# Hybrid attention, recurrence and pooling block with gated feed-forward layer

A Trainium2 kernel in raw Bass, and a series of changes to it. Each change is traced through the code, then its result is given.

The kernel works through the sequence of 2048 tokens in four blocks of 512, and the queues `sp`, `pool`, `pe`, `act` and `dve` each run their own loop over `b`. Operands of the large products are split into a high and a low f32r part, and `pe` accumulates three of the four partial products in the banks of `ps`. The attention section goes through eight values of `x_`: `dve` masks the scores into `SM` and takes maxima into `st`, `act` takes exponentials, `pool` multiplies by the reciprocal of the denominator, `pe` transposes into banks 4 and 5, and `act` and `dve` split the result into `PT` for the product with the values. The recurrent branch is collected in `O`, normalised through `oss` and gated by `GT` in the same stretch of code. Named semaphores with counts per block order the engines, and `Steps` makes an engine wait for its own earlier instruction.

## The inputs

The reference program's inputs, by name, type and shape:

~~~text
x: float32 [1, 2048, 1024]
c: float32 [1, 1024]
w_ada: float32 [1, 1024, 6144]
b_ada: float32 [1, 6144]
g_pre_mix: float32 [1, 1024]
g_post_mix: float32 [1, 1024]
w_in: float32 [1, 1024, 2048]
hg_lb_logits: float32 [1, 256]
hg_norm: float32 [1, 64]
pool_w: float32 [1, 4, 64, 64]
pool_scale: float32 [1, 256]
attn_sinks: float32 [1, 8]
w_out: float32 [1, 1024, 1024]
g_pre_ffn: float32 [1, 1024]
g_post_ffn: float32 [1, 1024]
w_up: float32 [1, 1024, 5632]
conv_w: float32 [1, 3, 5632]
conv_b: float32 [1, 5632]
w_down: float32 [1, 2816, 1024]
~~~

## The kernel

This version passes the check below. Parts that the changes do not touch are left out, as marked.

~~~python
import concourse.bass as bass
from concourse import mybir
from contextlib import ExitStack
P = 128
D = 1024
S = 2048
BT = 512
NB = S // BT
TT = BT // P
KD = D // P
DIN = 2048
FF = 2816
NFF = FF // P
FH = (8, 8, 6)
J0 = (0, 8, 16)
HH, HD = 4, 64
CH = 64
NC = BT // CH
AH, AD = 8, 64
WIN = 128
NEG = -3.0e38
EPS = 1e-6
LEVELS = (32, 16, 8, 4, 2, 1)
E_ = 16 + BT
UK = 8
RING = 4
IN_PAIRS = (2, 0, 4, 14, 10, 12, 8, 6)
U_IN, U_OUT = 16, 8
U_UP = tuple(2 * n for n in FH)
OFF_OUT = U_IN
OFF_UP = tuple(U_IN + U_OUT + sum(U_UP[:f]) + KD * f for f in range(3))
OFF_DN = tuple(OFF_UP[f] + U_UP[f] for f in range(3))
UNITS = OFF_DN[2] + KD
OUT_K = ((2, 3), (0, 1), (4, 5), (6, 7))
DN_K = (((0, 1), (2, 3), (4, 5), (6, 7)),) * 2 + (((0, 1), (2,), (3, 4), (5,)),)
E_IN = U_IN - 4
E_DN0 = E_IN + U_UP[0]
E_UP = (E_IN, E_DN0 + 2 * TT, E_DN0 + 2 * TT + U_UP[1])
EVACS = E_UP[2] + U_UP[2]
ADA_SLOTS = 3
ADA_LOADS = 6 * D // 512
ACT_STEPS, DVE_STEPS, UP_STEPS, POOL_STEPS = 28, 103, 16, 19
def place(u):
    for off, kts in ((OFF_OUT, OUT_K),) + tuple(zip(OFF_DN, DN_K)):
        if off <= u < off + 8:
            ks, pair = kts[u % 4], kts[u % 4] + kts[u % 4 ^ 1]
            return False, (min(ks) - min(pair)) * 512, len(ks) * 512
    return True, (u % 2) * P, P
class Steps:
    def __init__(self, eng, sem, base=0):
        self.eng, self.sem, self.base, self.n = eng, sem, base, 0
    def __call__(self, ins):
        self.n += 1
        ins.then_inc(self.sem, 1)
        self.eng.wait_ge(self.sem, self.base + self.n)
def hymba_block(nc, x, c, w_ada, b_ada, g_pre_mix, g_post_mix, w_in, hg_norm, pool_w, pool_scale,
# ... lines 57 to 59 left out
    ALU = mybir.AluOpType
    ACT = mybir.ActivationFunctionType
    AX = mybir.AxisListType.X
# ... lines 63 to 71 left out
    with ctx:
        def sb(name, shape, dt=fp32, at=ctx):
            return at.enter_context(nc.sbuf_tensor(name, shape, dt))
        def sem(name):
            return ctx.enter_context(nc.semaphore(name))
# ... lines 77 to 82 left out
        XT = sb("XT", [P, TT, D], fp32, res)
        res.close()
        att = ExitStack()
        AQ = sb("AQ", [P, AH, BT], f32r, att)
        att.close()
        dg = ExitStack()
        DG = sb("DG", [P, 16, P], fp32, dg)
# ... lines 90 to 92 left out
        G = sb("G", [P, 2, D])
# ... lines 94 to 98 left out
        VT = sb("VT", [P, 90])
        CW = sb("CW", [P, 4, 2 * NFF])
        MOD = sb("MOD", [P, 48])
        AB = sb("AB", [P, 2, 2, KD])
        GC = sb("GC", [P, 2, KD])
# ... lines 104 to 108 left out
        PW = sb("PW", [P, 2, 2, P], f32r)
# ... lines 110 to 118 left out
        VA = sb("VA", [P, 2, TT + 1, P], f32r)
        PVc = sb("PVc", [P, 2, 16])
        SS = sb("SS", [P, NC + 1, 2, HD])
        EB = sb("EB", [P, 2, NC])
# ... lines 123 to 125 left out
        XN = sb("XN", [P, TT, D], fp32, nrm)
        nrm.close()
        mix = ExitStack()
        def mb(name, shape, dt=fp32):
            return sb(name, shape, dt, mix)
        GT = mb("GT", [P, TT, 256])
        KDT = mb("KDT", [P, TT, 256])
        O = mb("O", [P, TT, 256])
        R = mb("R", [P, 2, BT])
        fst = ExitStack()
        F = sb("F", [P, 2, BT], fp32, fst)
        fst.close()
        PV = mb("PV", [P, 2, 16 + BT])
        Q = mb("Q", [P, 2, BT])
        K = mb("K", [P, 2, BT])
        B = mb("B", [P, 2, BT])
        A = mb("A", [P, TT, HH, P])
        VH = mb("VH", [P, TT, 256])
        T1 = mb("T1", [P, 2, BT])
        T2 = mb("T2", [P, 2, BT])
        QE = mb("QE", [P, 2, BT])
        early = ExitStack()
        UT = sb("UT", [P, 3, BT], fp32, early)
        KG = sb("KG", [P, 2, BT], fp32, early)
        ZB = sb("ZB", [P, 2, 2 * BT], fp32, early)
        ZR = sb("ZR", [P, 2, 2 * TT, P], fp32, early)
        early.close()
        late = ExitStack()
        SM = sb("SM", [P, 3, 4, 2 * WIN], fp32, late)
        PT = sb("PT", [P, 2, 2, 4, P], f32r, late)
# ... lines 156 to 158 left out
        def fb(name, shape, dt=fp32):
            return sb(name, shape, dt, ffn)
        XN_ = fb("XN_place", [P, TT, D])
        pTh = fb("pTh", [P, FH[0], BT], f32r)
        pTl = fb("pTl", [P, FH[0], BT], f32r)
        Y = fb("Y", [P, TT, D])
# ... lines 165 to 169 left out
        XN__ = sb("XN_place2", [P, TT, D], fp32, pre)
        stage = sb("stage", [P, 3, P], fp32, pre)
        PW32 = sb("PW32", [P, 2, 64], fp32, pre)
        AW = sb("AW", [P, ADA_SLOTS, KD, 512], fp32, pre)
        AA = sb("AA", [P, ADA_SLOTS, 512], fp32, pre)
        pre.close()
        ps = ctx.enter_context(nc.psum_tensor("ps", [P, 8, 512], fp32))
        names = """ada0 ada1 ada2 ada_sum ada_steps ab_ready next_loaded next_sq next_r raw0 raw1 w_hi w_lo unit_done ada_mm params const_ready stage_tr stage_taken cact_ready mod_ready dg_ready
          g_mm g_taken x_loaded out_stored prep_r xn_ready prep_tr t32_ready t32_split acc_taken softplus logk k_ready qk_ready
          b_ready q_softplus q_sub q_exp q_ready bexp qe_ready kdd kdexp kd_ready lev_sub lev_exp z_ready level_mm level_taken
          tok_tr tok_taken dstate_mm state_ready pool_ready pool_mm hgo_mm hgo_taken oss_ready or_ready g_softplus g_sub g_exp o_ready hgt_tr
          q_hi q_lo k_hi k_lo va_hi va_lo att_hi att_lo rden p_norm s_mm masked probs es_ready p_tr pt_hi pt_lo pv_mm tile_done half_ready premul fin_r fin_done conv_done gelu_done
          prod_ready ph_ready p_ready y_added act_steps dve_steps dve_up act_ada pool_steps pe_fence dve_fence""".split()
        s = {n: sem(n) for n in names}
        def split_place(u):
            chan, start, n = place(u)
            q = (u // 2) % 2
            if chan:
                return raw[:, q, :, start:start + n], wh[:, u % RING, :, :], wl[:, u % RING, :, :]
            return (raw[:, q, :, :].rearrange("p k n -> p (k n)")[:, start:start + n],
                    *(w[:, u % RING, :, :].rearrange("p k n -> p (k n)")[:, 0:n] for w in (wh, wl)))
        def odd_high(x_):
            return K[0:64, x_ % 2, 0:256].bitcast(f32r).rearrange("p (j q) -> p j q", j=2)
        val32 = O[:].rearrange("p t n -> p (t n)")[:, 0:BT]
        block = ctx.enter_context(nc.Block())
        @block.sync
        def _(sp):
            def rows(dst, p0, src, n):
                sp.dma_start(stage[p0:p0 + n, dst, :], src.rearrange("l (r q) -> (l r) q", q=P)).then_inc(s["params"], 16)
            rows(0, 0, b_ada, 48)
            rows(0, 48, g_pre_mix, 8)
# ... lines 201 to 207 left out
            rows(2, 44, conv_b, 44)
            sp.dma_start(sink[:], attn_sinks.to_broadcast([P, AH])).then_inc(s["params"], 16)
            sp.dma_start(hn[:], hg_norm.to_broadcast([P, HD])).then_inc(s["params"], 16)
            for a in range(2):
                sp.dma_start(PW32[64 * a:64 * a + 64, :, :],
                             pool_w[0, a::2, :, :].rearrange("g c d -> c g d")).then_inc(s["params"], 16)
            def load(slot, src, kt):
                sp.dma_start(raw[:, slot, 0:kt, :], src).then_inc(s[f"raw{slot}"], 16)
            for q in range(ADA_SLOTS):
                sp.dma_start(AW[:, q, :, :], w_ada_d[:, :, q * 512:q * 512 + 512]).then_inc(s[f"ada{q}"], 16)
# ... lines 218 to 228 left out
                def load_pair(base, q, src, kt):
                    sp.wait_ge(s["w_lo"], base + 2 * (q - 1))
                    load(q % 2, src, kt)
                def load_half(base, q, w, k0, kt, n):
                    sp.wait_ge(s["w_lo"], base + 2 * (q - 1))
                    sp.dma_start(raw[:, q % 2, :, :].rearrange("p k n -> p (k n)")[:, 0:kt * 512]
                                 .rearrange("p (k n) -> p k n", n=512), w[:, k0:k0 + kt, n * 512:n * 512 + 512])\
                      .then_inc(s[f"raw{q % 2}"], 16)
# ... lines 237 to 262 left out
        def _(pool):
# ... lines 264 to 301 left out
            def low(base, u):
                src, hi, lo = split_place(u)
                pool.wait_ge(s["w_hi"], base + (u + 1))
                pool.tensor_tensor(lo, src, hi.bitcast(fp32), ALU.subtract).then_inc(s["w_lo"], 1)
# ... lines 306 to 308 left out
            with pool.Fori(0, NB) as b:
                ub_, eb_ = b * UNITS, b * EVACS
                def refill(base, u):
                    pool.wait_ge(s["unit_done"], base + (u - RING + 1))
                    low(base, u)
                for u in range(RING, OFF_OUT + RING):
                    refill(ub_, u)
                    if u == 13:
                        pool.wait_ge(s["va_hi"], b + 1)
                        pool.tensor_tensor(VA[:, 1, 1:, :].rearrange("p t n -> p (t n)"), val32,
                                           VA[:, 0, 1:, :].rearrange("p t n -> p (t n)").bitcast(fp32),
                                           ALU.subtract).then_inc(s["va_lo"], 1)
                def over_denominator(x_):
                    v = x_ % 3
                    pool.wait_ge(s["rden"], b * 8 + x_ + 1)
                    pool.tensor_tensor(SM[:, v, :, :], SM[:, v, :, :],
                                       st[:, 5, v, :].unsqueeze(2).to_broadcast([P, 4, 2 * WIN]), ALU.mult)\
                        .then_inc(s["p_norm"], 1)
# ... lines 327 to 333 left out
                WA, WB = (y[:].rearrange("p a n -> p (a n)")[:, 0:E_] for y in (O, T1))
# ... lines 335 to 345 left out
                        step(pool.tensor_tensor(R[r, a, :], y[r, 16:], invw[r, a:a + 1].to_broadcast([64, BT]), ALU.mult))
                step(pool.tensor_tensor(R[:], R[:], PV[:, :, 16:], ALU.subtract))
                step(pool.tensor_tensor(hTh[:, 0:2, :], R[:], ones[:, 0:1].unsqueeze(2).to_broadcast([P, 2, BT]), ALU.mult))
                step(pool.tensor_tensor(hTl[:, 0:2, :], R[:], hTh[:, 0:2, :].bitcast(fp32), ALU.subtract))
                step(pool.tensor_tensor(corr[:], one, one, ALU.mult))
                pool.tensor_tensor(PVc[:], PV[:, :, BT:BT + 16], one, ALU.mult).then_inc(s["pool_ready"], 1)
                assert step.n == POOL_STEPS, step.n
                for x_ in range(1, 8):
                    over_denominator(x_)
                for u in range(OFF_OUT + RING, OFF_UP[0]):
                    refill(ub_, u)
                for f in range(3):
                    with pool.Fori(0, FH[f] // 2) as i:
                        for u in range(4):
                            refill(ub_ + i * 4, OFF_UP[f] + u)
                    for u in range(KD):
# ... lines 362 to 365 left out
        def _(pe):
            mm, tr = nc.tensor.matmul, nc.tensor.transpose
            def fenced(sem_, value):
                pe.wait_ge(sem_, value)
                pe.sem_inc(s["pe_fence"], 1)
# ... lines 371 to 400 left out
            with pe.Fori(0, NB) as b:
                ub_, eb_, tb = b * UNITS, b * EVACS, b * 20 + 8
                def weights(base, u):
                    pe.wait_ge(s["w_hi"], base + (u + 1))
                    pe.wait_ge(s["w_lo"], base + (u + 1))
# ... lines 406 to 414 left out
                def product_tm(u, n, ks, ph, hi, lo, first, last, bank_free=None):
                    flat = lambda w, j: w[:, u % RING, :, :].rearrange("p k n -> p (k n)")[:, j * 512:j * 512 + 512]
                    for t in range(TT):
                        if bank_free:
                            pe.wait_ge(s[bank_free[0]], bank_free[1] + t)
                        for j, k in enumerate(ks):
                            h, l = (y[:, k, t * P:t * P + P] for y in (hi, lo))
                            f, e = first and j == 0, last and j == len(ks) - 1
                            mm(ps[:, 4 * n + t, :], h, flat(wh, j), start=f, stop=False)
                            mm(ps[:, 4 * n + t, :], l, flat(wh, j), start=False, stop=False)
                            ins = mm(ps[:, 4 * n + t, :], h, flat(wl, j), start=False, stop=e)
                        if last and t < TT - 1:
                            ins.then_inc(s["tile_done"], 1)
                    ins.then_inc(s["unit_done"], 1)
# ... lines 429 to 435 left out
                def transposed(k, bank, tiles):
                    for t in tiles:
                        ins = tr(ps[:, bank, t * P:t * P + P], XN[:, t, k * P:k * P + P], ident[:])
                    return ins
# ... lines 440 to 447 left out
                def two_tiles(buf, a0, g):
                    return lambda i: buf[:, a0 + i % 2, (2 * g + i // 2) * P:(2 * g + i // 2) * P + P]
# ... lines 450 to 549 left out
                for x_ in range(8):
# ... lines 551 to 554 left out
                    if x_:
                        pe.wait_ge(s["pt_lo"], b * 16 + 2 * x_)
                    if x_ == 1:
                        pe.wait_ge(s["hgo_taken"], b * 2 + 2)
                    for g in range(2):
                        for n in range(4):
                            ins = tr(ps[:, 4 + g, n * P:n * P + P],
                                     SM[:, x_ % 3, n, g * P:g * P + P], ident[:])
                        ins.then_inc(s["p_tr"], 1)
                    if x_ != 1 and x_ + 3 < 8:
                        scores(x_ + 3)
                    if x_ == 0:
                        pe.wait_ge(s["pt_lo"], b * 16 + 2)
                        pe.wait_ge(s["qe_ready"], b + 1)
                        recurrence()
                        pe.wait_ge(s["t32_ready"], tb + 2)
                        pe.wait_ge(s["va_lo"], b + 1)
                    if x_ >= 2:
                        pe.wait_ge(s["att_lo"], b * 16 + 2 * (x_ - 1))
                    for g in range(2):
                        pe.wait_ge(s["pt_lo"], b * 16 + (2 * x_ + g + 1))
                        dst = ps[0:64, 6 + x_ % 2, :]
                        p_ = [PT[:, i, g].rearrange("p n q -> p (n q)") for i in range(2)]
# ... lines 578 to 580 left out
                        ins = mm(dst, v_[0], p_[1], start=False, stop=(g == 1))
                    ins.then_inc(s["pv_mm"], 1)
                def out_unit(u):
                    i = u % 4
                    weights(ub_, OFF_OUT + u)
                    if u < 2:
                        pe.wait_ge(s["t32_split"], tb + 2 * (i + 1))
                    elif u < 4:
                        pe.wait_ge(s["att_lo"], b * 16 + 2 * (5 + i))
                    product_tm(OFF_OUT + u, u // 4, OUT_K[i], 0, hTh, hTl, i == 0, i == 3,
                               None)
                pe.wait_ge(s["pt_lo"], b * 16 + 16)
                pe.wait_ge(s["o_ready"], b + 1)
                for a in range(2):
                    for t in range(TT):
                        ins = tr(ps[:, 4 + a, t * P:t * P + P], O[:, t, a * P:a * P + P], ident[:])
                    ins.then_inc(s["hgt_tr"], 1)
                pe.wait_ge(s["masked"], b * 8 + 8)
                out_unit(0)
# ... lines 600 to 648 left out
        def _(act):
            act.preload_act_table_set("natural_log_exp_and_others")
            def high(u):
                src, hi, _ = split_place(u)
                act.activation(hi, src, ACT.Copy).then_inc(s["w_hi"], 1)
            act.wait_ge(s["stage_taken"], 1)
            act.activation(cact[:], VT[:, 82:90], ACT.Exp, scale=-1.0).then_inc(s["act_ada"], 1)
            def next_square(t):
                act.activation(T32[:].rearrange("p a n -> p (a n)"), XN[:, t, :], ACT.Square,
                               accum_out=ss[:, 0, t:t + 1]).then_inc(s["next_sq"], 1)
            def next_inv_rms(count):
                act.wait_ge(s["next_sq"], count)
                act.activation(ss[:, 0, :], ss[:, 0, :], ACT.Ln, scale=1.0 / D, bias=eps[:]).then_inc(s["next_sq"], 1)
                act.wait_ge(s["next_sq"], count + 1)
                act.activation(rs[:, 0, :], ss[:, 0, :], ACT.Exp, scale=-0.5).then_inc(s["next_r"], 1)
            act.wait_ge(s["next_loaded"], 16)
            for t in range(TT):
                if t:
                    act.wait_ge(s["next_sq"], t)
                next_square(t)
            next_inv_rms(TT)
            for u in range(RING):
                act.wait_ge(s[f"raw{u // 2}"], 16)
                high(u)
            act.wait_ge(s["ab_ready"], 1)
            for k in range(KD):
                act.wait_ge(s["prep_tr"], k + 1)
                if k >= 2:
                    act.wait_ge(s["t32_split"], k - 1)
                act.activation(T32[:, k % 2, :], ps[:, 4 + k % 4, :], ACT.Identity, scale=AB[:, 0, 0, k:k + 1],
                               bias=AB[:, 0, 1, k:k + 1]).then_inc(s["t32_ready"], 1)
            for i in range(4):
                act.wait_ge(s["g_mm"], i + 1)
                act.activation(G[:, i // 2, (i % 2) * 512:(i % 2) * 512 + 512], ps[:, 4 + i, :], ACT.Copy)\
                   .then_inc(s["g_taken"], 1)
            with act.Fori(0, NB) as b:
                ub_, eb_, tb = b * UNITS, b * EVACS, b * 20 + 8
                step = Steps(act, s["act_steps"], b * ACT_STEPS)
                def refill(base, u, n=None):
                    act.wait_ge(s["unit_done"], base + (u - RING + 1))
                    act.wait_ge(s[f"raw{(u // 2) % 2}"], base * 4 + 16 * (1 + u // 4))
                    high(u if n is None else n)
                def tile_done(ph, n, t):
                    if t < TT - 1:
                        act.wait_ge(s["tile_done"], b * 24 + (6 * ph + 3 * n + t + 1))
                    else:
                        off = (OFF_OUT,) + OFF_DN
                        act.wait_ge(s["unit_done"], ub_ + (off[ph] + 4 * n + 4))
                def inv_rms(z, t, width, src, junk, signal):
                    step(act.activation(junk, src, ACT.Square, accum_out=ss[:, z, t:t + 1]))
                    step(act.activation(ss[:, z, t:t + 1], ss[:, z, t:t + 1], ACT.Ln, scale=1.0 / width, bias=eps[:]))
                    act.activation(rs[:, z, t:t + 1], ss[:, z, t:t + 1], ACT.Exp, scale=-0.5).then_inc(s[signal], 1)
                def to32(q, src, scale=None, bias=None):
                    act.wait_ge(s["t32_split"], tb + (q - 1))
                    if scale is None:
                        ins = act.activation(T32[:, q % 2, :], src, ACT.Copy)
                    elif bias is None:
                        ins = act.activation(T32[:, q % 2, :], src, ACT.Identity, scale=scale)
                    else:
                        ins = act.activation(T32[:, q % 2, :], src, ACT.Identity, scale=scale, bias=bias)
                    ins.then_inc(s["t32_ready"], 1)
                def prep(z, k):
                    act.wait_ge(s["prep_tr"], b * 16 + (8 if z else 16) + k + 1)
                    bank = k if z else 4 + k % 4
                    to32((4 if z else 12) + k, ps[:, bank, :], AB[:, z, 0, k:k + 1], AB[:, z, 1, k:k + 1])
                def take(e, dst, src=None):
                    act.activation(dst, ps[:, e % 4, :] if src is None else src, ACT.Copy).then_inc(s["acc_taken"], 1)
                def done(u):
                    act.wait_ge(s["unit_done"], ub_ + (u + 1))
# ... lines 718 to 746 left out
                def level_exp(l):
                    w = LEVELS[l]
                    act.wait_ge(s["lev_sub"], b * 6 + l + 1)
                    v = ZB[:, l % 2, :].rearrange("p (n w) -> p n w", w=2 * w)
                    act.activation(v[:, :, w:2 * w], v[:, :, w:2 * w], ACT.Exp).then_inc(s["lev_exp"], 1)
                    act.activation(v[:, :, 0:w], v[:, :, 0:w], ACT.Exp, scale=-1.0).then_inc(s["lev_exp"], 1)
                level_exp(0)
                def token_tile(x_, dst):
                    act.wait_ge(s["tok_tr"], b * 7 + x_ + 1)
                    act.activation(dst, ps[:, 6 + x_ % 2, :], ACT.Copy).then_inc(s["tok_taken"], 1)
                def pair_tile(x_, buf, g):
                    token_tile(x_, buf[:, 2 * g:2 * g + 2, :].rearrange("p t n -> p (t n)"))
# ... lines 759 to 772 left out
                def query_high(u):
                    for par in range(2):
                        r = slice(64 * par, 64 * par + 64)
                        act.activation(AQ[r, 2 * (u - 8) + par, :], ps[r, u % 4, :], ACT.Copy).then_inc(s["q_hi"], 1)
                for u in (8, 9):
                    done(u)
                    query_high(u)
                    refill(ub_, u + 4)
                token_tile(2, val32)
                act.wait_ge(s["tok_taken"], b * 7 + 3)
                act.activation(VA[:, 0, 1:, :].rearrange("p t n -> p (t n)"), val32, ACT.Copy).then_inc(s["va_hi"], 1)
                level_exp(1)
                for u in (10, 11):
# ... lines 786 to 801 left out
                pair_tile(4, GT, 1)
                pair_tile(5, KDT, 0)
                pair_tile(6, KDT, 1)
                level_exp(5)
                def exps(x_):
                    act.wait_ge(s["masked"], b * 8 + x_ + 1)
                    v = x_ % 3
                    for n in range(4):
                        act.activation(SM[:, v, n, :], SM[:, v, n, :], ACT.Exp, bias=st[:, 1, v, n:n + 1],
                                       accum_out=st[:, 3, v, n:n + 1]).then_inc(s["probs"], 1)
                    act.activation(st[:, 4, v, :], st[:, 2, v, :], ACT.Exp).then_inc(s["es_ready"], 1)
                def probs_high(x_):
                    for g in range(2):
                        act.wait_ge(s["p_tr"], b * 16 + (2 * x_ + g + 1))
                        if x_ and g == 0:
                            act.wait_ge(s["pv_mm"], b * 8 + x_)
                        act.activation(PT[:, 0, g].rearrange("p n q -> p (n q)"), ps[:, 4 + g, :], ACT.Copy)\
                           .then_inc(s["pt_hi"], 1)
                def att_high(x_):
                    t, hh = x_ // 2, x_ % 2
                    act.wait_ge(s["pv_mm"], b * 8 + x_ + 1)
                    odd = hTh[64:128, 4 + 2 * hh:6 + 2 * hh, t * P:t * P + P]
                    for par, dst in ((0, hTh[0:64, 4 + 2 * hh:6 + 2 * hh, t * P:t * P + P]), (1, odd)):
                        act.activation(dst, ps[0:64, 6 + x_ % 2, par * 256:par * 256 + 256]
                                       .rearrange("p (j q) -> p j q", j=2), ACT.Copy).then_inc(s["att_hi"], 1)
                    act.wait_ge(s["att_hi"], b * 24 + 3 * x_ + 2)
                    act.activation(odd_high(x_), odd.bitcast(fp32), ACT.Copy).then_inc(s["att_hi"], 1)
                act.wait_ge(s["kd_ready"], b + 1)
                act.wait_ge(s["tok_taken"], b * 7 + 7)
                flatT2 = T2[:].rearrange("p a n -> p (a n)")
                step(act.activation(flatT2, GT[:].rearrange("p t n -> p (t n)"), ACT.Abs))
                step(act.activation(flatT2, flatT2, ACT.Exp, scale=-1.0))
                act.activation(flatT2, flatT2, ACT.Ln, bias=ones[:, 0:1]).then_inc(s["g_softplus"], 1)
                exps(0)
                probs_high(0)
                exps(1)
                act.wait_ge(s["g_sub"], b + 1)
                act.activation(T2[:], T2[:], ACT.Exp).then_inc(s["g_exp"], 1)
                exps(2)
                act.wait_ge(s["pool_mm"], b + 1)
                for a in range(2):
                    to32(a, ps[:, 6 + a, :], VT[:, 80 + a:81 + a])
                act.wait_ge(s["hgo_mm"], b + 1)
                act.wait_ge(s["pool_ready"], b + 1)
                for g in range(2):
                    act.activation(O[:].rearrange("p t (j par n) -> p par t j n", par=2, n=HD)[:, g],
                                   ps[:, 4 + g, :].rearrange("p (t j n) -> p t j n", t=TT, n=HD), ACT.Copy)\
                       .then_inc(s["hgo_taken"], 1)
                att_high(0)
                for x_ in range(1, 8):
                    probs_high(x_)
                    if x_ + 2 < 8:
                        exps(x_ + 2)
                    att_high(x_)
                    if x_ == 4:
                        act.wait_ge(s["oss_ready"], b + 1)
                        step(act.activation(oss[:, 1, :], oss[:, 0, :], ACT.Ln, scale=1.0 / HD, bias=eps[:]))
                        act.activation(oss[:, 1, :], oss[:, 1, :], ACT.Exp, scale=-0.5).then_inc(s["or_ready"], 1)
                for a in range(2):
                    act.wait_ge(s["hgt_tr"], b * 2 + a + 1)
                    to32(2 + a, ps[:, 4 + a, :])
                refill(ub_, OFF_OUT + 4)
                for u in range(5, 7):
                    refill(ub_, OFF_OUT + u)
                def half_squares(t, n):
                    tile_done(0, n, t)
                    act.activation(T32[:, n, :], ps[:, 4 * n + t, :], ACT.Square, accum_out=(
                        ss[:, 1, t:t + 1] if n else oh[:, 0, t:t + 1])).then_inc(s["half_ready"], 1)
                act.wait_ge(s["t32_split"], tb + 4)
                for t in range(TT):
# ... lines 872 to 879 left out
                def post_mix(t):
# ... lines 881 to 883 left out
                    step(act.activation(ss[:, 1, t:t + 1], ss[:, 1, t:t + 1], ACT.Ln, scale=1.0 / D,
                                        bias=oh[:, 1, t:t + 1]))
                    act.activation(rs[:, 1, t:t + 1], ss[:, 1, t:t + 1], ACT.Exp, scale=-0.5).then_inc(s["fin_r"], 1)
                def norm2(t):
                    act.wait_ge(s["fin_done"], b * 8 + t + 1)
                    inv_rms(2, t, D, XT[:, t, :], XN[:, t, :], "prep_r")
# ... lines 890 to 901 left out
                    def take_up(u):
                        act.wait_ge(s["unit_done"], base + (OFF_UP[f] + u + 1))
                        act.wait_ge(s["conv_done"], m + (u + 1))
                        act.activation(ub[:, u, 2:], ps[:, u, :], ACT.Copy).then_inc(s["acc_taken"], 1)
                        refill(base, OFF_UP[f] + u + 4, OFF_DN[f] + u if last else OFF_UP[f] + u)
                    def gelu(u):
                        act.wait_ge(s["conv_done"], m + (4 + u + 1))
                        act.activation(cv[:, u, :], cv[:, u, :], ACT.Gelu_apprx_tanh).then_inc(s["gelu_done"], 1)
                    def hidden_high(u):
                        act.wait_ge(s["prod_ready"], jb + (u + 1))
                        row = ds(i * 2 + u, 1) if not isinstance(i, int) else slice(i * 2 + u, i * 2 + u + 1)
                        act.activation(pTh[:, row, :].rearrange("p a n -> p (a n)"), P32[:, u, :], ACT.Copy)\
                           .then_inc(s["ph_ready"], 1)
# ... lines 915 to 923 left out
                for f in range(3):
# ... lines 925 to 930 left out
                    for u in range(KD):
                        refill(ub_, OFF_DN[f] + u + 4)
                        if f == 0 and u in (3, 7):
                            for t in range(TT):
                                tile_done(1, u // 4, t)
                                act.activation(Y[:, t, (u // 4) * 512:(u // 4) * 512 + 512], ps[:, 4 * (u // 4) + t, :],
                                               ACT.Copy).then_inc(s["acc_taken"], 1)
                        if f == 1 and u < TT:
                            if u == 0:
# ... lines 940 to 951 left out
        def _(dve):
            V = nc.vector
            tt, ts, stt = V.tensor_tensor, V.tensor_scalar, V.scalar_tensor_tensor
            pre_ = Steps(dve, s["dve_up"])
            def fenced(sem_, value):
                dve.wait_ge(sem_, value)
                dve.sem_inc(s["dve_fence"], 1)
            dve.wait_ge(s["const_ready"], 1)
            dve.sem_inc(s["conv_done"], 4)
            dve.sem_inc(s["y_added"], 8)
            dve.wait_ge(s["params"], 16 * 14)
            pre_(V.tensor_copy(sinks[:].rearrange("p g (par j) -> p g par j", par=2),
                               sink[:].rearrange("p (g j par) -> p g par j", g=2, j=2)))
            for q in range(2):
                r = slice(64 * q, 64 * q + 64)
                pre_(V.tensor_copy(PW[r, 0, :, r], PW32[r]))
                pre_(tt(PW[r, 1, :, r], PW32[r], PW[r, 0, :, r].bitcast(fp32), ALU.subtract))
            dve.wait_ge(s["stage_tr"], 3)
            V.tensor_copy(VT[:], ps[:, 1, 0:90]).then_inc(s["stage_taken"], 1)
            V.tensor_copy(CW[:, 0:2, :].rearrange("p a n -> p (a n)"), ps[:, 2, 0:88]).then_inc(s["stage_taken"], 1)
            V.tensor_copy(CW[:, 2:4, :].rearrange("p a n -> p (a n)"), ps[:, 3, 0:88]).then_inc(s["stage_taken"], 1)
            dve.wait_ge(s["stage_taken"], 3)
            dve.wait_ge(s["act_ada"], 1)
            pre_(ts(cact[:], cact[:], 1.0, None, ALU.add))
            pre_(V.reciprocal(cact[:], cact[:]))
            tt(cact[:], cact[:], VT[:, 82:90], ALU.mult).then_inc(s["cact_ready"], 1)
            def ada(i):
                for q in range(ADA_SLOTS):
# ... lines 980 to 994 left out
            def scale_and_shift(z):
                sh, sc = (MOD[:, 24 * z + 8 * i:24 * z + 8 * i + 8] for i in range(2))
                pre_(stt(AB[:, z, 0, :], sc, 1.0, VT[:, 48 + 16 * z:56 + 16 * z], ALU.add, ALU.mult))
                return pre_(V.tensor_copy(AB[:, z, 1, :], sh)) if z else V.tensor_copy(AB[:, z, 1, :], sh)
# ... lines 999 to 1027 left out
            with dve.Fori(0, NB) as b:
                eb_, tb = b * EVACS, b * 20 + 8
                step = Steps(dve, s["dve_steps"], b * DVE_STEPS)
                def normalise(t):
                    dve.wait_ge(s["prep_r"], b * TT + t + 1)
                    ts(XN[:, t, :], XT[:, t, :], rs[:, 2, t:t + 1], None, ALU.mult).then_inc(s["xn_ready"], 1)
                def split(q, k):
                    dve.wait_ge(s["t32_ready"], tb + (q + 1))
                    step(V.tensor_copy(hTh[:, k, :], T32[:, q % 2, :]))
                    tt(hTl[:, k, :], T32[:, q % 2, :], hTh[:, k, :].bitcast(fp32), ALU.subtract)\
                        .then_inc(s["t32_split"], 1)
# ... lines 1039 to 1050 left out
                def chunks(y):
                    return y[:].rearrange("p a (n w) -> p (a n) w", w=CH)
# ... lines 1053 to 1075 left out
                def level_take(o):
                    if o == 0:
                        dve.wait_ge(s["level_mm"], b * 7 + 1)
                        tt(A[:].rearrange("p t h n -> p (t h) n"), ident[:].unsqueeze(1).to_broadcast([P, 16, P]),
                           ps[:, 4, 0:16].unsqueeze(2).to_broadcast([P, 16, P]), ALU.mult).then_inc(s["level_taken"], 1)
                        return
                    w = LEVELS[o - 1]
                    fenced(s["level_mm"], b * 7 + o + 1)
                    for g in range(2):
                        src = ps[:, 4 + 2 * (o % 2) + g, :].rearrange("p (a n w) -> p a n w", a=8, w=w)
                        dst = A[:, 2 * g:2 * g + 2, :, :].rearrange("p t h (n w) -> p (t h) n w", w=2 * w)[:, :, :, w:2 * w]
                        m = hgmask[:, o - 1, :].rearrange("p (n w) -> p n w", w=w)\
                            .unsqueeze(1).to_broadcast([P, 8, 64 // w, w])
                        V.copy_predicated(dst, m.bitcast(i32), src).then_inc(s["level_taken"], 1)
                def mask_and_max(x_):
                    t, hh, v, k = x_ // 2, x_ % 2, x_ % 3, x_ % 2
                    dve.wait_ge(s["s_mm"], b * 8 + x_ + 1)
                    if x_ >= 3:
                        dve.wait_ge(s["p_tr"], b * 16 + 2 * (x_ - 2))
                    m = amask[:, 1 if t == 0 else 0, :].unsqueeze(1).to_broadcast([P, 4, 2 * WIN])
                    step(stt(SM[:, v, :, :], ps[:, 2 * k:2 * k + 2, :].rearrange("p a (h n) -> p (a h) n", h=2),
                             AD ** -0.5, m, ALU.mult, ALU.add))
                    step(V.tensor_reduce(st[:, 0, v, :], SM[:, v, :, :], axis=AX, op=ALU.max))
                    step(tt(st[:, 0, v, :], st[:, 0, v, :], sinks[:, hh, :], ALU.max))
                    step(ts(st[:, 1, v, :], st[:, 0, v, :], -1.0, None, ALU.mult))
                    tt(st[:, 2, v, :], sinks[:, hh, :], st[:, 0, v, :], ALU.subtract).then_inc(s["masked"], 1)
                def denominator(x_):
                    v = x_ % 3
                    dve.wait_ge(s["probs"], b * 32 + 4 * x_ + 4)
                    dve.wait_ge(s["es_ready"], b * 8 + x_ + 1)
                    step(tt(st[:, 5, v, :], st[:, 3, v, :], st[:, 4, v, :], ALU.add))
                    V.reciprocal(st[:, 5, v, :], st[:, 5, v, :]).then_inc(s["rden"], 1)
                def probs_low(x_):
                    for g in range(2):
                        dve.wait_ge(s["pt_hi"], b * 16 + (2 * x_ + g + 1))
                        hi, lo = (PT[:, i, g].rearrange("p n q -> p (n q)") for i in range(2))
                        tt(lo, ps[:, 4 + g, :], hi.bitcast(fp32), ALU.subtract).then_inc(s["pt_lo"], 1)
                def att_low(x_):
                    t, hh = x_ // 2, x_ % 2
                    for par in range(2):
                        dve.wait_ge(s["att_hi"], b * 24 + 3 * x_ + 2 + par)
                        r = slice(64 * par, 64 * par + 64)
                        hi = odd_high(x_) if par else hTh[0:64, 4 + 2 * hh:6 + 2 * hh, t * P:t * P + P]
                        tt(hTl[r, 4 + 2 * hh:6 + 2 * hh, t * P:t * P + P],
                           ps[0:64, 6 + x_ % 2, par * 256:par * 256 + 256].rearrange("p (j q) -> p j q", j=2),
                           hi.bitcast(fp32), ALU.subtract).then_inc(s["att_lo"], 1)
                def query_low(u):
                    for par in range(2):
                        dve.wait_ge(s["q_hi"], b * 8 + 2 * (u - 8) + 2)
                        r, other = slice(64 * par, 64 * par + 64), slice(64 * (1 - par), 64 * (1 - par) + 64)
                        h = 2 * (u - 8) + par
                        tt(AQ[other, h, :], ps[r, u % 4, :], AQ[r, h, :].bitcast(fp32), ALU.subtract)\
                            .then_inc(s["q_lo"], 1)
# ... lines 1129 to 1135 left out
                dve.wait_ge(s["k_ready"], b + 1)
                tt(KG[:], K[:], T2[:], ALU.mult).then_inc(s["kd_ready"], 1)
                tt(R[:], Q[:], K[:], ALU.mult).then_inc(s["qk_ready"], 1)
                level_mul(0)
                for o in range(len(LEVELS) + 1):
# ... lines 1141 to 1146 left out
                    if o == 0:
                        dve.wait_ge(s["k_hi"], b * 4 + 4)
                        for kv in range(2):
                            r = slice(64 * kv, 64 * kv + 64)
                            for ph in range(2):
                                tt(KT2[64 * ph:64 * ph + 64, 1, kv, WIN:], F[r, 0, :],
                                   KT2[r, 0, kv, WIN:].bitcast(fp32), ALU.subtract).then_inc(s["k_lo"], 1)
                    if o < 2:
                        query_low(8 + 2 * o)
                        query_low(9 + 2 * o)
                    if o == 4:
                        mask_and_max(0)
                denominator(0)
                mask_and_max(1)
                for n in range(NC):
                    dve.wait_ge(s["dstate_mm"], b + 1)
                    for a in range(2):
                        ins = stt(SS[:, n + 1, a, :], SS[:, n, a, :], EB[:, a, n:n + 1],
                                  ps[:, 6 + n % 2, (n // 2) * P + a * 64:(n // 2) * P + a * 64 + 64], ALU.mult, ALU.add)
                        if a:
                            ins.then_inc(s["state_ready"], 1)
                            dve.wait_ge(s["state_ready"], b * 8 + n + 1)
                        else:
                            step(ins)
                probs_low(0)
                dve.wait_ge(s["g_softplus"], b + 1)
                flatGT = GT[:].rearrange("p t n -> p (t n)")
                stt(flat(T2), flatGT, 0.0, flat(T2), ALU.min, ALU.subtract).then_inc(s["g_sub"], 1)
                mask_and_max(2)
                heads = lambda y: y.rearrange("p t (h n) -> p (t h) n", h=HH)
                dve.wait_ge(s["g_exp"], b + 1)
                step(tt(flatGT, flatGT, flat(T2), ALU.mult))
                step(tt(heads(GT[:]), heads(GT[:]), hn[:].unsqueeze(1).to_broadcast([P, 16, HD]), ALU.mult))
                denominator(1)
                mask_and_max(3)
                for a in range(2):
                    split(a, 2 + a)
                att_low(0)
                T1o = flat(T1).rearrange("p (h n) -> p h n", n=HD)
                for x_ in range(1, 8):
                    if x_ + 1 < 8:
                        denominator(x_ + 1)
                    probs_low(x_)
                    if x_ + 3 < 8:
                        mask_and_max(x_ + 3)
                    att_low(x_)
                    if x_ == 2:
                        step(tt(T1o, heads(O[:]), heads(O[:]), ALU.mult))
                        V.tensor_reduce(oss[:, 0, :], T1o, axis=AX, op=ALU.add).then_inc(s["oss_ready"], 1)
                    if x_ == 5:
                        dve.wait_ge(s["or_ready"], b + 1)
                        step(tt(heads(O[:]), heads(O[:]), oss[:, 1, :].unsqueeze(2).to_broadcast([P, 16, HD]), ALU.mult))
                    if x_ == 6:
                        tt(O[:], O[:], GT[:], ALU.mult).then_inc(s["o_ready"], 1)
                for a in range(2):
                    split(2 + a, a)
                step(V.tensor_copy(SS[:, 0, :, :], SS[:, NC, :, :]))
                step(V.tensor_copy(KT2[:, :, :, 0:WIN], KT2[:, :, :, BT:BT + WIN]))
                step(V.tensor_copy(VA[:, :, 0, :], VA[:, :, TT, :]))
                step(V.tensor_copy(amask[:, 1, :], amask[:, 0, :]))
                def tile_done(ph, n, t):
                    if t < TT - 1:
                        dve.wait_ge(s["tile_done"], b * 24 + (6 * ph + 3 * n + t + 1))
                    else:
                        off = (OFF_OUT,) + OFF_DN
                        dve.wait_ge(s["unit_done"], b * UNITS + (off[ph] + 4 * n + 4))
# ... lines 1213 to 1216 left out
                def post_mix(t):
                    dve.wait_ge(s["fin_r"], b * 2 * TT + t + 1)
                    dve.wait_ge(s["premul"], b * TT + t + 1)
                    step(stt(XN[:, t, 512:], ps[:, 4 + t, :], rs[:, 1, t:t + 1], G[:, 0, 512:], ALU.mult, ALU.mult))
                    step(stt(XT[:, t, 0:512], XN[:, t, 0:512], rs[:, 1, t:t + 1], XT[:, t, 0:512], ALU.mult, ALU.add))
                    tt(XT[:, t, 512:], XT[:, t, 512:], XN[:, t, 512:], ALU.add).then_inc(s["fin_done"], 1)
                post_mix(0)
                for t in range(1, TT):
# ... lines 1225 to 1246 left out
                        def gated(u):
                            dve.wait_ge(s["gelu_done"], jb + (u + 1))
                            dve.wait_ge(s["conv_done"], m + (4 + 2 + u + 1))
                            tt(P32[:, u, :], cv[:, u, :], cv[:, 2 + u, :], ALU.mult).then_inc(s["prod_ready"], 1)
                        def hidden_low(u):
                            dve.wait_ge(s["ph_ready"], jb + (u + 1))
                            row = ds(i * 2 + u, 1)
                            tt(pTl[:, row, :].rearrange("p a n -> p (a n)"), P32[:, u, :],
                               pTh[:, row, :].bitcast(fp32).rearrange("p a n -> p (a n)"), ALU.subtract)\
                                .then_inc(s["p_ready"], 1)
# ... lines 1257 to 1285 left out
_INS = ["x", "c", "w_ada", "b_ada", "g_pre_mix", "g_post_mix", "w_in", "hg_norm", "pool_w", "pool_scale", "attn_sinks",
        "w_out", "g_pre_ffn", "g_post_ffn", "w_up", "conv_w", "conv_b", "w_down"]
def kernel(**inputs):
# ... lines 1289 to 1294 left out
    for name in _INS:
        a = _np.ascontiguousarray(inputs[name])
        arrays[f"in_{name}_dram"] = a
        args.append(nc.dram_tensor(f"in_{name}_dram", a.shape, _mybir.dt.from_np(a.dtype), kind="ExternalInput").ap())
    args.append(nc.dram_tensor("out_0_dram", (1, S, D), _mybir.dt.float32, kind="ExternalOutput").ap())
# ... lines 1300 to 1303 left out
~~~

## The check

Each version is built for the chip and then run in the instruction-level simulator with its race detector on. The run must end, and the outputs must be finite and agree with the reference within bounds. A version can fail by a data race (a PSUM bank conflict among them), a semaphore race, a deadlock, NaN or inf, wrong values, a read of memory that it has not written, or a refusal by the build. The simulator fills memory that was never written with NaN and refuses most reads of bytes that still belong to an earlier tile.

## Change 1, to the kernel above

This one passes the check and is taken as given; a later change starts from it.

~~~diff
--- before.py
+++ after.py
@@ -177,7 +177,7 @@
         names = """ada0 ada1 ada2 ada_sum ada_steps ab_ready next_loaded next_sq next_r raw0 raw1 w_hi w_lo unit_done ada_mm params const_ready stage_tr stage_taken cact_ready mod_ready dg_ready
           g_mm g_taken x_loaded out_stored prep_r xn_ready prep_tr t32_ready t32_split acc_taken softplus logk k_ready qk_ready
           b_ready q_softplus q_sub q_exp q_ready bexp qe_ready kdd kdexp kd_ready lev_sub lev_exp z_ready level_mm level_taken
-          tok_tr tok_taken dstate_mm state_ready pool_ready pool_mm hgo_mm hgo_taken oss_ready or_ready g_softplus g_sub g_exp o_ready hgt_tr
+          tok_tr tok_taken dstate_mm state_ready pool_ready pool_mm hgo_mm hgo_taken oss_ready or_ready g_softplus g_sub g_exp o_squared o_gated o_ready hgt_tr
           q_hi q_lo k_hi k_lo va_hi va_lo att_hi att_lo rden p_norm s_mm masked probs es_ready p_tr pt_hi pt_lo pv_mm tile_done half_ready premul fin_r fin_done conv_done gelu_done
           prod_ready ph_ready p_ready y_added act_steps dve_steps dve_up act_ada pool_steps pe_fence dve_fence""".split()
         s = {n: sem(n) for n in names}
~~~

## Change 2, to the kernel above

~~~diff
--- before.py
+++ after.py
@@ -853,7 +853,7 @@
                     if x_ + 2 < 8:
                         exps(x_ + 2)
                     att_high(x_)
-                    if x_ == 4:
+                    if x_ == 5:
                         act.wait_ge(s["oss_ready"], b + 1)
                         step(act.activation(oss[:, 1, :], oss[:, 0, :], ACT.Ln, scale=1.0 / HD, bias=eps[:]))
                         act.activation(oss[:, 1, :], oss[:, 1, :], ACT.Exp, scale=-0.5).then_inc(s["or_ready"], 1)
~~~

On the scalar engine, the `Ln` and `Exp` over `oss` that signal `or_ready` move from the end of loop pass `x_ == 4` to the end of pass `x_ == 5`. Two things are to be checked: whether `act` can reach the `or_ready` increment without work that `dve` issues after its `or_ready` wait, and whether the `act_steps` counts that `step` waits for keep their order and total.

In pass 5 `act` issues `probs_high(5)`, `exps(7)` and `att_high(5)`, then waits for `oss_ready`, which `dve` signals in its pass 2. Counted within a block, `att_high(5)` needs `pv_mm` 6, and for that `pe` needs `pt_lo` 12 and `att_lo` 8. `probs_low(5)` raises `pt_lo` to 12 in pass 5 of `dve`, ahead of the `or_ready` wait, and `att_low(3)` raises `att_lo` to 8. `exps(7)` needs `masked` 8, from `mask_and_max(7)` in pass 4. `pool` needs `rden` 6, from `denominator(5)` in pass 4. `att_low(5)` waits for `att_hi` 18, which `att_high(5)` supplies before `act` turns to `oss`. Everything `act` needs stands ahead of the wait on `dve`, so no circle closes.

Each `step` call adds one to `n`, increments `act_steps` and waits for that count. Between the old position and the new one stand only `probs_high(5)`, `exps(7)` and `att_high(5)`, and none of them calls `step`. The `Ln` keeps its number, the total stays 28, and the `Exp` still follows the wait on the `Ln`.

Verdict: it passes the check.

Result: the version passed the check.

## Change 3, on top of change 1

~~~diff
--- before.py
+++ after.py
@@ -39,7 +39,7 @@
 EVACS = E_UP[2] + U_UP[2]
 ADA_SLOTS = 3
 ADA_LOADS = 6 * D // 512
-ACT_STEPS, DVE_STEPS, UP_STEPS, POOL_STEPS = 28, 103, 16, 19
+ACT_STEPS, DVE_STEPS, UP_STEPS, POOL_STEPS = 28, 99, 16, 21
 def place(u):
     for off, kts in ((OFF_OUT, OUT_K),) + tuple(zip(OFF_DN, DN_K)):
         if off <= u < off + 8:
@@ -349,9 +349,23 @@
                 step(pool.tensor_tensor(hTl[:, 0:2, :], R[:], hTh[:, 0:2, :].bitcast(fp32), ALU.subtract))
                 step(pool.tensor_tensor(corr[:], one, one, ALU.mult))
                 pool.tensor_tensor(PVc[:], PV[:, :, BT:BT + 16], one, ALU.mult).then_inc(s["pool_ready"], 1)
-                assert step.n == POOL_STEPS, step.n
+                flatGT = GT[:].rearrange("p t n -> p (t n)")
+                heads = lambda y: y.rearrange("p t (h n) -> p (t h) n", h=HH)
                 for x_ in range(1, 8):
                     over_denominator(x_)
+                    if x_ == 1:
+                        pool.wait_ge(s["g_exp"], b + 1)
+                        step(pool.tensor_tensor(flatGT, flatGT, T2[:].rearrange("p a n -> p (a n)"), ALU.mult))
+                    if x_ == 2:
+                        step(pool.tensor_tensor(heads(GT[:]), heads(GT[:]), hn[:].unsqueeze(1).to_broadcast([P, 16, HD]),
+                                                ALU.mult))
+                    if x_ == 3:
+                        pool.wait_ge(s["hgo_taken"], b * 2 + 2)
+                        pool.tensor_tensor(T1[:].rearrange("p a n -> p (a n)"), O[:].rearrange("p t n -> p (t n)"),
+                                           O[:].rearrange("p t n -> p (t n)"), ALU.mult).then_inc(s["o_squared"], 1)
+                    if x_ == 4:
+                        pool.tensor_tensor(O[:], O[:], GT[:], ALU.mult).then_inc(s["o_gated"], 1)
+                assert step.n == POOL_STEPS, step.n
                 for u in range(OFF_OUT + RING, OFF_UP[0]):
                     refill(ub_, u)
                 for f in range(3):
@@ -853,7 +867,7 @@
                     if x_ + 2 < 8:
                         exps(x_ + 2)
                     att_high(x_)
-                    if x_ == 4:
+                    if x_ == 5:
                         act.wait_ge(s["oss_ready"], b + 1)
                         step(act.activation(oss[:, 1, :], oss[:, 0, :], ACT.Ln, scale=1.0 / HD, bias=eps[:]))
                         act.activation(oss[:, 1, :], oss[:, 1, :], ACT.Exp, scale=-0.5).then_inc(s["or_ready"], 1)
@@ -1174,9 +1188,6 @@
                 stt(flat(T2), flatGT, 0.0, flat(T2), ALU.min, ALU.subtract).then_inc(s["g_sub"], 1)
                 mask_and_max(2)
                 heads = lambda y: y.rearrange("p t (h n) -> p (t h) n", h=HH)
-                dve.wait_ge(s["g_exp"], b + 1)
-                step(tt(flatGT, flatGT, flat(T2), ALU.mult))
-                step(tt(heads(GT[:]), heads(GT[:]), hn[:].unsqueeze(1).to_broadcast([P, 16, HD]), ALU.mult))
                 denominator(1)
                 mask_and_max(3)
                 for a in range(2):
@@ -1190,14 +1201,14 @@
                     if x_ + 3 < 8:
                         mask_and_max(x_ + 3)
                     att_low(x_)
-                    if x_ == 2:
-                        step(tt(T1o, heads(O[:]), heads(O[:]), ALU.mult))
+                    if x_ == 4:
+                        dve.wait_ge(s["o_squared"], b + 1)
                         V.tensor_reduce(oss[:, 0, :], T1o, axis=AX, op=ALU.add).then_inc(s["oss_ready"], 1)
-                    if x_ == 5:
+                    if x_ == 6:
                         dve.wait_ge(s["or_ready"], b + 1)
-                        step(tt(heads(O[:]), heads(O[:]), oss[:, 1, :].unsqueeze(2).to_broadcast([P, 16, HD]), ALU.mult))
-                    if x_ == 6:
-                        tt(O[:], O[:], GT[:], ALU.mult).then_inc(s["o_ready"], 1)
+                        dve.wait_ge(s["o_gated"], b + 1)
+                        tt(heads(O[:]), heads(O[:]), oss[:, 1, :].unsqueeze(2).to_broadcast([P, 16, HD]), ALU.mult)\
+                            .then_inc(s["o_ready"], 1)
                 for a in range(2):
                     split(2 + a, a)
                 step(V.tensor_copy(SS[:, 0, :, :], SS[:, NC, :, :]))
~~~

The two `GT` products, the squaring of `O` and the product of `O` with `GT` move from `dve` to `pool`, the `oss` work shifts to later passes, and the step totals change. Two things are to be checked: whether the `o_gated` product overwrites `O` only after the squaring has read it and `GT` is final, and whether `POOL_STEPS` and `DVE_STEPS` equal the steps issued per block.

`pool` squares `O` at `x_ == 3`, after `hgo_taken` shows both copies by `act`, and overwrites `O` at `x_ == 4`. Both instructions cover the same partitions. The Trainium skill's "GPSIMD Engine Reference" states that each core serves its own 16 partitions of every instruction and starts the next when its share is finished, so on the chip a core has read its part of `O` before it writes it; the page does not say whether the race detector accepts that without a wait between the two. The first `GT` product waits for `g_exp`, and both are `step` calls that wait for completion, so `GT` is final.

`dve` reduces `T1` in pass 4 after `o_squared`, which `pool` reaches with `rden` 4 from pass 2. It scales `O` in pass 6 after `or_ready`, given in pass 5 of `act`, and `o_gated`, which needs `rden` 5 from pass 3. No wait looks forward.

`pool` had 19 steps and gains the two `GT` products: 21, counted at the moved assertion. `dve` loses the two `GT` products, the square and the scaling step, which now carries `o_ready`: 103 less 4 is 99.

Verdict: it passes the check.

Result: the version passed the check.

## Change 4, to the kernel above

~~~diff
--- before.py
+++ after.py
@@ -586,10 +586,10 @@
                     if u < 2:
                         pe.wait_ge(s["t32_split"], tb + 2 * (i + 1))
                     elif u < 4:
-                        pe.wait_ge(s["att_lo"], b * 16 + 2 * (5 + i))
+                        pe.wait_ge(s["att_lo"], b * 8 + 5 + i)
                     product_tm(OFF_OUT + u, u // 4, OUT_K[i], 0, hTh, hTl, i == 0, i == 3,
                                None)
-                pe.wait_ge(s["pt_lo"], b * 16 + 16)
+                pe.wait_ge(s["pt_lo"], b * 8 + 8)
                 pe.wait_ge(s["o_ready"], b + 1)
                 for a in range(2):
                     for t in range(TT):
@@ -667,9 +667,6 @@
                     act.wait_ge(s["next_sq"], t)
                 next_square(t)
             next_inv_rms(TT)
-            for u in range(RING):
-                act.wait_ge(s[f"raw{u // 2}"], 16)
-                high(u)
             act.wait_ge(s["ab_ready"], 1)
             for k in range(KD):
                 act.wait_ge(s["prep_tr"], k + 1)
@@ -679,8 +676,11 @@
                                bias=AB[:, 0, 1, k:k + 1]).then_inc(s["t32_ready"], 1)
             for i in range(4):
                 act.wait_ge(s["g_mm"], i + 1)
-                act.activation(G[:, i // 2, (i % 2) * 512:(i % 2) * 512 + 512], ps[:, 4 + i, :], ACT.Copy)\
+                act.activation(G[:, i // 2, (i % 2) * 512:(i % 2) * 512 + 512], ps[:, i, :], ACT.Copy)\
                    .then_inc(s["g_taken"], 1)
+            for u in range(RING):
+                act.wait_ge(s[f"raw{u // 2}"], 16)
+                high(u)
             with act.Fori(0, NB) as b:
                 ub_, eb_, tb = b * UNITS, b * EVACS, b * 20 + 8
                 step = Steps(act, s["act_steps"], b * ACT_STEPS)
@@ -805,18 +805,17 @@
                 level_exp(5)
                 def exps(x_):
                     act.wait_ge(s["masked"], b * 8 + x_ + 1)
-                    v = x_ % 3
+                    v = x_ % 2
                     for n in range(4):
                         act.activation(SM[:, v, n, :], SM[:, v, n, :], ACT.Exp, bias=st[:, 1, v, n:n + 1],
                                        accum_out=st[:, 3, v, n:n + 1]).then_inc(s["probs"], 1)
                     act.activation(st[:, 4, v, :], st[:, 2, v, :], ACT.Exp).then_inc(s["es_ready"], 1)
                 def probs_high(x_):
-                    for g in range(2):
-                        act.wait_ge(s["p_tr"], b * 16 + (2 * x_ + g + 1))
-                        if x_ and g == 0:
-                            act.wait_ge(s["pv_mm"], b * 8 + x_)
-                        act.activation(PT[:, 0, g].rearrange("p n q -> p (n q)"), ps[:, 4 + g, :], ACT.Copy)\
-                           .then_inc(s["pt_hi"], 1)
+                    act.wait_ge(s["p_tr"], b * 8 + x_ + 1)
+                    if x_:
+                        act.wait_ge(s["pv_mm"], b * 8 + x_)
+                    act.activation(PT[:, 0].rearrange("p g n q -> p g (n q)"), ps[:, 4:6, :], ACT.Copy)\
+                       .then_inc(s["pt_hi"], 1)
                 def att_high(x_):
                     t, hh = x_ // 2, x_ % 2
                     act.wait_ge(s["pv_mm"], b * 8 + x_ + 1)
~~~

The change merges `probs_high` into one copy, halves several `pe` wait counts, indexes `exps` slots by `x_ % 2`, reads `G` from banks 0 to 3, and moves the first `high` calls later. Two things are to be checked: whether the `pt_hi` increments of `probs_high` reach every count `probs_low` waits for, and whether slot `v` in `exps` is the one `mask_and_max` filled for that `x_`.

`probs_high` now increments `pt_hi` once per `x_`, while `probs_low(0)` still waits for 1 and then 2. The second increment belongs to `probs_high(1)`, behind `pv_mm` 1, which `pe` gives only after `pt_lo` 2 from `probs_low(0)`. That circle closes. `mask_and_max` fills slot `x_ % 3` and `exps` takes `x_ % 2`: for `x_` 2 these are slots 2 and 0, so the wrong slot is read.

Both faults lie inside `act.Fori`, and the copies into `G` come before it. They wait for `g_mm` `i + 1`. The diff leaves the `pe` work behind `g_mm` alone, and the kernel took its products from `ps[:, 4 + i, :]`, so they lie in banks 4 to 7. In this phase banks 1 to 3 serve the parameter columns that `dve` takes as `ps[:, 1, 0:90]`, `ps[:, 2, 0:88]` and `ps[:, 3, 0:88]`; the printed copies that read whole banks there, through `take`, belong to the block loop. Copying 512 columns each from `ps[:, i, :]` therefore reads parts of `ps` before they are written.

Verdict: it reads memory that it has not written, or goes out of bounds.

Result: the version read memory that it had not written, or went out of bounds.

~~~text
RuntimeError: Attempt to read data for psum tensor ps (id: 1) accessed memory that's partially uninitialized
~~~

## Change 5, to the kernel above

~~~diff
--- before.py
+++ after.py
@@ -1106,19 +1106,15 @@
                     step(tt(st[:, 5, v, :], st[:, 3, v, :], st[:, 4, v, :], ALU.add))
                     V.reciprocal(st[:, 5, v, :], st[:, 5, v, :]).then_inc(s["rden"], 1)
                 def probs_low(x_):
-                    for g in range(2):
-                        dve.wait_ge(s["pt_hi"], b * 16 + (2 * x_ + g + 1))
-                        hi, lo = (PT[:, i, g].rearrange("p n q -> p (n q)") for i in range(2))
-                        tt(lo, ps[:, 4 + g, :], hi.bitcast(fp32), ALU.subtract).then_inc(s["pt_lo"], 1)
+                    dve.wait_ge(s["pt_hi"], b * 8 + x_ + 1)
+                    hi, lo = (PT[:, i].rearrange("p g n q -> p g (n q)") for i in range(2))
+                    tt(lo, ps[:, 4:6, :], hi.bitcast(fp32), ALU.subtract).then_inc(s["pt_lo"], 1)
                 def att_low(x_):
                     t, hh = x_ // 2, x_ % 2
-                    for par in range(2):
-                        dve.wait_ge(s["att_hi"], b * 24 + 3 * x_ + 2 + par)
-                        r = slice(64 * par, 64 * par + 64)
-                        hi = odd_high(x_) if par else hTh[0:64, 4 + 2 * hh:6 + 2 * hh, t * P:t * P + P]
-                        tt(hTl[r, 4 + 2 * hh:6 + 2 * hh, t * P:t * P + P],
-                           ps[0:64, 6 + x_ % 2, par * 256:par * 256 + 256].rearrange("p (j q) -> p j q", j=2),
-                           hi.bitcast(fp32), ALU.subtract).then_inc(s["att_lo"], 1)
+                    dve.wait_ge(s["att_hi"], b * 8 + x_ + 1)
+                    hi, lo = (y[:, 4 + 2 * hh:6 + 2 * hh, t * P:t * P + P] for y in (hTh, hTl))
+                    tt(lo, ps[:, 6 + x_ % 2, 0:256].rearrange("p (j q) -> p j q", j=2), hi.bitcast(fp32), ALU.subtract)\
+                        .then_inc(s["att_lo"], 1)
                 def query_low(u):
                     for par in range(2):
                         dve.wait_ge(s["q_hi"], b * 8 + 2 * (u - 8) + 2)
@@ -1157,7 +1153,6 @@
                     if o == 4:
                         mask_and_max(0)
                 denominator(0)
-                mask_and_max(1)
                 for n in range(NC):
                     dve.wait_ge(s["dstate_mm"], b + 1)
                     for a in range(2):
@@ -1169,6 +1164,7 @@
                         else:
                             step(ins)
                 probs_low(0)
+                mask_and_max(1)
                 dve.wait_ge(s["g_softplus"], b + 1)
                 flatGT = GT[:].rearrange("p t n -> p (t n)")
                 stt(flat(T2), flatGT, 0.0, flat(T2), ALU.min, ALU.subtract).then_inc(s["g_sub"], 1)
@@ -1177,27 +1173,25 @@
                 dve.wait_ge(s["g_exp"], b + 1)
                 step(tt(flatGT, flatGT, flat(T2), ALU.mult))
                 step(tt(heads(GT[:]), heads(GT[:]), hn[:].unsqueeze(1).to_broadcast([P, 16, HD]), ALU.mult))
-                denominator(1)
-                mask_and_max(3)
+                T1o = flat(T1).rearrange("p (h n) -> p h n", n=HD)
+                dve.wait_ge(s["hgo_taken"], b * 2 + 2)
+                step(tt(T1o, heads(O[:]), heads(O[:]), ALU.mult))
+                V.tensor_reduce(oss[:, 0, :], T1o, axis=AX, op=ALU.add).then_inc(s["oss_ready"], 1)
                 for a in range(2):
                     split(a, 2 + a)
                 att_low(0)
-                T1o = flat(T1).rearrange("p (h n) -> p h n", n=HD)
+                denominator(1)
+                mask_and_max(3)
+                dve.wait_ge(s["or_ready"], b + 1)
+                step(tt(heads(O[:]), heads(O[:]), oss[:, 1, :].unsqueeze(2).to_broadcast([P, 16, HD]), ALU.mult))
+                tt(O[:], O[:], GT[:], ALU.mult).then_inc(s["o_ready"], 1)
                 for x_ in range(1, 8):
+                    probs_low(x_)
                     if x_ + 1 < 8:
                         denominator(x_ + 1)
-                    probs_low(x_)
-                    if x_ + 3 < 8:
-                        mask_and_max(x_ + 3)
+                    if x_ > 1 and x_ + 2 < 8:
+                        mask_and_max(x_ + 2)
                     att_low(x_)
-                    if x_ == 2:
-                        step(tt(T1o, heads(O[:]), heads(O[:]), ALU.mult))
-                        V.tensor_reduce(oss[:, 0, :], T1o, axis=AX, op=ALU.add).then_inc(s["oss_ready"], 1)
-                    if x_ == 5:
-                        dve.wait_ge(s["or_ready"], b + 1)
-                        step(tt(heads(O[:]), heads(O[:]), oss[:, 1, :].unsqueeze(2).to_broadcast([P, 16, HD]), ALU.mult))
-                    if x_ == 6:
-                        tt(O[:], O[:], GT[:], ALU.mult).then_inc(s["o_ready"], 1)
                 for a in range(2):
                     split(2 + a, a)
                 step(V.tensor_copy(SS[:, 0, :, :], SS[:, NC, :, :]))
~~~

On `dve`, `probs_low` and `att_low` each become one subtraction with one increment, the `O` and `oss` work moves ahead of the `x_` loop, and `denominator` and `mask_and_max` calls are reordered. Two things are to be checked: whether the `pt_lo` increments reach the counts `pe` waits for, and whether `act` can signal `or_ready` without work that `dve` issues after waiting for it.

`probs_low(0)` now adds one to `pt_lo`, and `pe` waits for `b * 16 + 2` before `recurrence()`. The next increment is in `probs_low(1)`, behind `att_low(0)`, which needs `att_hi`, hence `pv_mm` 1, which `pe` gives after that wait. The counts fall short and a circle closes.

`act` signals `or_ready` after `att_high(4)`, which needs `pv_mm` 5 and so `probs_low(1)` to `probs_low(4)`. `dve` issues those in the loop behind its `or_ready` wait: a second circle.

A fault in `probs_low(0)` itself precedes both. It waits for `pt_hi` 1 in block 0 and reads `ps[:, 4:6, :]`, banks 4 and 5. `act` gives that increment with its `g` 0 copy, after `p_tr` 1, which covers the transposes into bank 4 only. The transposes into bank 5 end with `p_tr` 2, and nothing on `dve` has waited for that. The Trainium skill's "PSUM — Partial Sum Buffer" makes two engines in one bank and quadrant a collision, so this read races the `pe` writes to bank 5.

Verdict: it fails with a data race.

Result: the version failed with a data race.

~~~text
PsumBankConflict: PSUM bank conflict (core 0): DVE READ(ps) and the earlier PE WRITE(ps) both use PSUM bank 5, partitions 0-31, and nothing orders them: the earlier instruction is PE instruction #619 and engine DVE is only synchronized with PE instructions through #615. Two engines may not access one 2048-byte PSUM bank within the same 32-partition quadrant at the same time, reads included and whether or not their bytes overlap (here partitions 0-127 on PE and 0-127 on DVE): the bank is one single-ported RAM per partition and the hardware does not arbitrate. On trn2 the NEFF runs to completion and NRT reports TRAINIUM_NC_ERROR_TYPE_PSUM_COLLISION (NRT_EXEC_COMPLETED_WITH_ERR, code 1004), a colliding read can return corrupted data and a colliding Activation or DVE write is mostly dropped; measured for every pairing of a PE write, an Activation read or write and a DVE read or write in one block, clean across quadrants and across banks. Order the two with a semaphore wait, or put them on different banks. (neuron-cc's scheduler fences such pairs, in a pass concourse does not run; Tile serializes the accesses to each PSUM bank.)
[cut]
~~~
